# A change to a kernel

A Trainium2 kernel in Tile. Each change is traced through the code before it is run; then its result is given, and at the end why.

## The inputs

From the reference program:

~~~python
D_MODEL = 2048
BATCH = 1
SEQ = 256
DEPTH = 1
MIX_W = D_MODEL
DN_HEADS = 8
DN_HEAD_DIM = MIX_W // (2 * DN_HEADS)
DN_W = DN_HEADS * DN_HEAD_DIM
SB_HEADS = 8
SB_HEAD_DIM = MIX_W // (2 * SB_HEADS)
SB_W = SB_HEADS * SB_HEAD_DIM
CONV_K = 4
DN_CHUNK = 64
SB_BLOCK = 128
D_FF = ((8 * D_MODEL // 3 + 255) // 256) * 256
PLE_DIM = 256
RMS_EPS = 1e-6
L2_EPS = 1e-6
IN_SIZES = (DN_W, DN_W, DN_W, DN_W, DN_HEADS, DN_HEADS, SB_W, SB_W, SB_W)
IN_COLS = sum(IN_SIZES)
IN_SPLITS = tuple(int(s) for s in np.cumsum(IN_SIZES)[:-1])
kernel_name = "hybrid_deltanet_stickbreaking_macaron_block"
_drawn_inputs = setup_inputs
def setup_inputs(seed: int = 0) -> dict:
    key = jax.random.key(seed)
    ks = jax.random.split(key, 24)
    f32 = jnp.float32
    nrm = lambda k, shape, fan_in: jax.random.normal(k, shape, f32) * (fan_in ** -0.5)
    gain = lambda k, shape: 1.0 + 0.02 * jax.random.normal(k, shape, f32)
    dt = jnp.exp(jax.random.uniform(ks[20], (DEPTH, DN_HEADS), f32, np.log(1e-3), np.log(1e-1)))
    return {
        "x": jax.random.normal(ks[0], (BATCH, SEQ, D_MODEL), f32),
        "p": jax.random.normal(ks[1], (DEPTH, BATCH, SEQ, PLE_DIM), f32),
        "ffn1_norm": gain(ks[2], (DEPTH, D_MODEL)),
        "ffn1_w_gu": nrm(ks[3], (DEPTH, D_MODEL, 2 * D_FF), D_MODEL),
        "ffn1_w_down": nrm(ks[4], (DEPTH, D_FF, D_MODEL), D_FF),
        "mix_norm": gain(ks[5], (DEPTH, D_MODEL)),
        "w_in": nrm(ks[6], (DEPTH, D_MODEL, IN_COLS), D_MODEL),
        "dn_conv": nrm(ks[7], (DEPTH, CONV_K, 3 * DN_W), CONV_K),
        "dn_a_log": jnp.log(jax.random.uniform(ks[8], (DEPTH, DN_HEADS), f32, 1.0, 16.0)),
        "dn_dt_bias": dt + jnp.log(-jnp.expm1(-dt)),
        "dn_out_norm": gain(ks[9], (DEPTH, DN_HEAD_DIM)),
        "w_out": nrm(ks[10], (DEPTH, MIX_W, D_MODEL), MIX_W),
        "ffn2_norm": gain(ks[11], (DEPTH, D_MODEL)),
        "ffn2_w_gu": nrm(ks[12], (DEPTH, D_MODEL, 2 * D_FF), D_MODEL),
        "ffn2_w_down": nrm(ks[13], (DEPTH, D_FF, D_MODEL), D_FF),
        "ple_norm": gain(ks[14], (DEPTH, D_MODEL)),
        "ple_w_gate": nrm(ks[15], (DEPTH, D_MODEL, D_MODEL), D_MODEL),
        "ple_w_proj": nrm(ks[16], (DEPTH, PLE_DIM, D_MODEL), PLE_DIM),
        "final_norm": gain(ks[17], (D_MODEL,)),
    }
def setup_inputs(seed=0):
    import zlib
    import numpy as np
    out = dict(_drawn_inputs(seed))
    spreads = {}
    factors = {'ffn1_norm': 6.215,
     'mix_norm': 3.966,
     'dn_out_norm': 22.244,
     'ffn2_norm': 22.129,
     'ple_norm': 200.0,
     'final_norm': 22.538,
     'ple_w_gate': 30.872,
     'p': 8.0,
     'ple_w_proj': 8.0}
    for name, (base, spread) in spreads.items():
        noise = np.random.default_rng([zlib.crc32(name.encode()), seed]).standard_normal(out[name].shape)
        drawn = base * np.exp(spread * noise) if base else spread * noise
        out[name] = __import__('jax').numpy.asarray(drawn.astype(out[name].dtype))
    for name, factor in factors.items():
        out[name] = (out[name] * factor).astype(out[name].dtype)
    return out
~~~

## The kernel

This version passes the check below. Parts that the changes do not touch are left out, as marked.

~~~python
from contextlib import ExitStack
import numpy as np
import concourse.bass as bass
import concourse.tile as tile
from concourse import mybir
from concourse._compat import with_exitstack
from concourse.masks import make_identity
F32 = mybir.dt.float32
F32R = mybir.dt.float32r
AF = mybir.ActivationFunctionType
ALU = mybir.AluOpType
AX = mybir.AxisListType
P = 128
T = 256
D = 2048
DFF = 5632
NB = 512
KD = D // P
KF = DFF // P
H = 8
LEAD = 2
PARTS = ((0, 3), (3, 7), (7, 11))
NS = 4
NS_DOWN = tuple(3 if i1 - i0 == 4 else 2 for i0, i1 in PARTS)
W_IN_ORDER = (2, 0, 4, 3, 1, 5, 8, 10, 12, 9, 11, 13, 6, 7)
NS_BEHIND = 2
PLAIN = {"1": 2, "2": 1}
EPS = 1e-6
QSCALE = P ** -0.5
@with_exitstack
def block_kernel(ctx, tc, a, out):
    nc = tc.nc
    PSUM = bass.MemoryType.PSUM
    cp = ctx.enter_context(tc.tile_pool(name="cp", bufs=1))
    wp = ctx.enter_context(tc.tile_pool(name="wp", bufs=1))
    act = ctx.enter_context(tc.tile_pool(name="act", bufs=1))
    sm = ctx.enter_context(tc.tile_pool(name="sm", bufs=1))
    ps = ctx.enter_context(tc.tile_pool(name="ps", bufs=1, space=PSUM))
    def mm_ps(name):
        return ps.tile([P, NB], F32, tag="mm", name=name, bufs=4)
    def mx_ps(name):
        return ps.tile([P, NB], F32, tag="mx", name=name, bufs=4)
    lanes = Lanes(4)
    dr = ctx.enter_context(tc.tile_pool(name="dr", bufs=1, space=bass.MemoryType.DRAM))
    def weight_pair(src, pool=wp, bufs=3, parts=1):
        raw = wp.tile([P, 2, NB], F32, tag="raw", name="raw", bufs=4)
        hi = pool.tile([P, 2, NB], F32R, tag="whi", name="whi", bufs=bufs)
        lo = pool.tile([P, 2, NB], F32R, tag="wlo", name="wlo", bufs=bufs)
        for i in range(parts):
            j = slice(2 * i // parts, 2 * (i + 1) // parts)
            nc.sync.dma_start(out=raw[:, j, :], in_=src[:, j, :])
        for i in range(parts):
            j = slice(2 * i // parts, 2 * (i + 1) // parts)
            nc.scalar.copy(hi[:, j, :], raw[:, j, :])
            nc.vector.tensor_tensor(out=lo[:, j, :], in0=raw[:, j, :], in1=hi[:, j, :], op=ALU.subtract)
        return hi, lo
    order, split, done = [], [], [0, 0]
    def next_weights():
        ahead = max(1, min(LEAD, done[1] // 2))
        while done[0] < len(order):
            kind, src = order[done[0]]
            if kind != "load" and sum(k == kind for k, _ in split) > (ahead if kind == "pair" else 1):
                break
            done[0] += 1
            if kind == "load":
                src()
            elif kind == "sum":
                split.append((kind, next(src.sums)))
            else:
                split.append((kind, weight_pair(src, parts=2 if not done[1] and not split else 1)))
        done[1] += 1
        return split.pop(0)[1]
    def accumulate(outs, xs, nk):
        for g in range(nk // 2):
            whi, wlo = next_weights()
            for j in range(2):
                k = 2 * g + j
                xh, xl = xs(k)
                for t in range(2):
                    c = slice(t * P, (t + 1) * P)
# ... lines 81 to 83 left out
                    nc.tensor.matmul(outs[t], xl[:, c], whi[:, j, :], start=False, stop=sp)
            lanes.step()
    def products(ps_t, t, xs, ws, n):
        for g, (whi, wlo) in enumerate(ws):
            for j in range(2):
                k = 2 * g + j
                xh, xl = xs(k)
                c = slice(t * P, (t + 1) * P)
                nc.tensor.matmul(ps_t, xh[:, c], whi[:, j, n], start=k == 0, stop=False)
                nc.tensor.matmul(ps_t, xh[:, c], wlo[:, j, n], start=False, stop=False)
                nc.tensor.matmul(ps_t, xl[:, c], whi[:, j, n], start=False, stop=k == 2 * len(ws) - 1)
    zero = act.tile([P, NB], F32, tag="junk", name="zero", bufs=1)
    nc.vector.memset(zero[:, 0:P], 0.0)
    idle = mx_ps("idle")
    for _ in range(10):
        nc.tensor.matmul(idle[:, 0:P], zero[:, 0:P], zero[:, 0:P], start=True, stop=True)
    fill = sm.tile([P, 64], F32, tag="fill", name="fill")
    nc.gpsimd.memset(fill, 0.0)
    gains = cp.tile([P, 4, KD], F32, tag="gains", name="gains")
    nc.scalar.dma_start(out=gains, in_=a["gains"])
    h = act.tile([P, 2, D], F32, tag="h", name="h")
    ident = cp.tile([P, P], F32, tag="ident", name="ident")
    make_identity(nc, ident)
    mhalf = cp.tile([P, 2 * H], F32, tag="mhalf", name="mhalf")
    nc.vector.memset(mhalf, -0.5)
    warm = cp.tile([P, 16], F32, tag="warm", name="warm")
    nc.scalar.copy(warm, mhalf)
    def new_nT():
        hi = [act.tile([P, 4, T], F32R, tag="nTh", name="nTh", bufs=4) for _ in range(4)]
        lo = [act.tile([P, 4, T], F32R, tag="nTl", name="nTl", bufs=4) for _ in range(4)]
        return hi, lo
    def picker(hi, lo):
        return lambda k: (hi[k // 4][:, k % 4, :], lo[k // 4][:, k % 4, :])
    def split_scaled(hi, lo, src, gain):
        nc.scalar.activation(hi, src, AF.Copy, scale=gain)
        nc.vector.scalar_tensor_tensor(out=lo, in0=src, scalar=gain, in1=hi.bitcast(F32),
                                       op0=ALU.mult, op1=ALU.subtract)
    def transposed(src, dst=None):
        scr = dr.tile([P, 2, 4, P], F32, tag="scr", name="scr", bufs=2)
        tmp = [act.tile([P, 4, P], F32, tag="nat", name="tb", bufs=4) for _ in range(2)]
        for t in range(2):
            nc.vector.transpose(tmp[t].rearrange("p c (j x) -> p c j x", j=4),
                                src(t).rearrange("p (j c x) -> p c j x", j=4, c=4))
        yield
        for t in range(2):
            nc.sync.dma_start(out=scr[:, t], in_=tmp[t])
        yield
        if dst is None:
            dst = [act.tile([P, 4, P], F32, tag="nat", name="tT", bufs=4) for _ in range(2)]
        for c in range(4):
            part = slice(32 * c, 32 * c + 32)
            if isinstance(dst, list):
                for t in range(2):
                    nc.sync.dma_start(out=dst[t][part], in_=scr[:, t, c, :].rearrange("(q x) i -> x q i", q=4))
            else:
                nc.sync.dma_start(out=dst[part], in_=scr[:, :, c, :].rearrange("(q x) t i -> x t q i", q=4))
        yield
        yield
        return dst
    def norm_block_behind(nT, which, j, tmp):
        hi, lo = nT
        yield
        tT = tmp()
        yield from transposed(lambda t: h[:, t, block(j)], tT)
        for kk in range(4):
            split_scaled(*(n[j][:, kk, :].rearrange("p (t q y) -> p (t q) y", t=2, q=4) for n in (hi, lo)),
                         tT[:, :, :, 32 * kk:32 * kk + 32].rearrange("p t q y -> p (t q) y"),
                         gains[:, which, 4 * j + kk:4 * j + kk + 1])
            if kk == 1:
                yield
    def norm_block(nT, which, j, tmp, new=mx_ps):
        if j < 3:
            lanes.add(0, norm_block_behind(nT, which, j, tmp))
            return
        hi, lo = nT
        for kk in range(2):
            tr = new("tr_n")
# ... lines 161 to 169 left out
    def sumsq(stat, t, c, col):
        n = c.stop - c.start
        junk = act.tile([P, NB], F32, tag="junk", name="junk", bufs=1)
        nc.scalar.activation(junk[:, 0:n], h[:, t, c], AF.Square, accum_out=stat[:, t, col:col + 1])
    def block(j):
        return slice(j * NB, (j + 1) * NB)
    def new_stat():
        st = sm.tile([P, 2, 5], F32, tag="stat", name="stat", bufs=2)
        nc.vector.memset(st, 0.0)
        return st
    def rstd(stat, t=None):
        st, n = (stat, 2) if t is None else (stat[:, t:t + 1, :], 1)
        r = sm.tile([P, n], F32, tag="rstd", name="rstd", bufs=2)
        nc.vector.tensor_reduce(out=r, in_=st, axis=AX.X, op=ALU.add)
        nc.vector.tensor_scalar(out=r, in0=r, scalar1=1.0 / D, scalar2=EPS, op0=ALU.mult, op1=ALU.add)
        r2 = sm.tile([P, n], F32, tag="rstd2", name="rstd2", bufs=2)
        nc.gpsimd.tensor_tensor(out=r2, in0=r, in1=mhalf[:, 0:n], op=ALU.pow)
        return r2
    current, sides = [None], {}
    class Group:
        def __init__(self, kind, part, src, quarters, ns, bank, nb=0):
            self.kind, self.part, self.src, self.ns, self.nb, self.bank = kind, part, src, ns, nb, bank
            self.quarters, self.raw, self.first = quarters, {}, False
            self.last = part == len(PARTS) - 1
            self.banks = self.follower = None
            self.plain = [(b, g) for b in range(2) for g in range(ns, len(src[0]))]
            if kind == "dn" and nb == 0:
                self.plain.sort(key=lambda x: x[1] >= len(src[0]) - 2)
            elif kind == "behind":
                self.plain.sort(key=lambda x: x[1] // 2)
            self.sums = self.all_sums()
        def new_banks(self):
            new = mx_ps if self.bank else mm_ps
            self.banks = [new(x) for x in (("d0", "d1") * 2 if self.kind == "dn" else ("g0", "g1", "u0", "u1"))]
        def load(self, j, b):
            self.raw[j, b] = raw = current[0].tile([P, NS, NB], F32, tag=self.home[j, b], name="R")[:, 0:self.ns]
            self.queue.dma_start(out=raw, in_=self.quarters[b][j])
        def loads(self, last=None):
            free = [last.home[q] for q in ((0, 1), (1, 0), (1, 1), (0, 0))] if last else ["R0", "R1", "R2", "R3"]
            self.queue = nc.gpsimd if last else nc.sync
            use = (0, 0), (0, 1), (1, 1), (1, 0)
            self.home = dict(zip(use, free))
            return [("load", lambda q=q: self.load(*q)) for q in use]
        def all_sums(self):
            fp = current[0]
            def halved(j, b):
                w = self.raw[j, b]
                hi = fp.tile([P, NS, NB], F32R, tag="shi", name="shi", bufs=2)[:, 0:self.ns]
                lo = fp.tile([P, NS, NB], F32R, tag="slo", name="slo", bufs=2)[:, 0:self.ns]
                keep(nc.scalar.copy(hi, w))
                nc.vector.tensor_tensor(out=lo, in0=w, in1=hi, op=ALU.subtract)
                return hi, lo
            def keep(ins):
                return tc.keep_in_program_order(ins) if self.first == "2" else ins
            def add(x, y):
                keep(nc.vector.tensor_tensor(out=self.raw[x], in0=self.raw[x], in1=self.raw[y], op=ALU.add))
            def add_loaded(x, y):
                if self.first:
                    return add(x, y)
                nc.gpsimd.dma_start(out=self.raw[x], in_=self.quarters[y[1]][y[0]], accum_op=ALU.add)
# ... lines 230 to 239 left out
        def product(self, i):
# ... lines 241 to 244 left out
            whi, wlo = next_weights()
            for g in range(self.ns):
                xh, xl = sides[self.kind](i, g)
                st, sp = i < 4 and g == 0, i < 4 and g == self.ns - 1
                nc.tensor.matmul(out, xh, whi[:, g, :], start=st, stop=False, skip_group_check=True)
                nc.tensor.matmul(out, xh, wlo[:, g, :], start=False, stop=False, skip_group_check=True)
                nc.tensor.matmul(out, xl, whi[:, g, :], start=False, stop=sp, skip_group_check=True)
            def add(out, x, op):
                part = act.tile([P, NB], F32, tag="nat", name="part", bufs=4)
                nc.scalar.copy(part, x)
                nc.vector.tensor_tensor(out=out, in0=out, in1=part, op=op)
            if i == 2:
                add(c21, c11, ALU.add)
                add(c12, c21, ALU.subtract)
            elif i == 3:
                add(c21, c22, ALU.subtract)
                add(c22, c12, ALU.add)
    def plan(n):
        def sources(name, blk):
            q, pairs = a[name + "q"][blk], a[name][blk]
            return [q[:, :, g, :].rearrange("j p n -> p j n") for g in range(q.shape[2])] + \
                [pairs[g] for g in range(pairs.shape[0])], q
        groups = []
        for p, (i0, i1) in enumerate(PARTS):
            for i in range(i0, i1):
                plain = PLAIN[n]
                if i < plain:
                    src = [([a[f"w_gu{n}0"][2 * i + b][g] for g in range(KD // 2)], None) for b in range(2)]
                else:
                    src = [sources("w_gu" + n, 2 * (i - plain) + b) for b in range(2)]
                groups.append(Group("gu", p, [x[0] for x in src], [x[1] for x in src], NS if i >= plain else 0,
                                    len(groups) % 2))
            for nb in (0, 2):
                src = [sources(f"w_down{n}{p}", nb + b) for b in range(2)]
                groups.append(Group("dn", p, [x[0] for x in src], [x[1] for x in src], NS_DOWN[p], len(groups) % 2, nb))
        if n == "2":
            src = [sources("w_behind", b) for b in range(2)]
            groups.append(Group("behind", len(PARTS), [x[0] for x in src], [x[1] for x in src], NS_BEHIND,
                                len(groups) % 2))
        if n == "1":
            groups[0].plain.sort(key=lambda x: x[1])
        made, carried = [], []
        for i, group in enumerate(groups):
            group.follower = follower = groups[i + 1] if i + 1 < len(groups) else None
            after = groups[i + 2] if i + 2 < len(groups) else None
            n_plain = len(group.plain)
            at, loads, carried = [], {0: carried}, []
            if follower is not None and follower.ns:
                first = 8 if not group.ns else 4 if follower.kind == "behind" else \
                    1 if group.kind == follower.kind else 2
                at = [min(first + j, n_plain - 1) for j in range(7)]
                if not group.ns:
                    follower.first = n
                    loads.setdefault(max(at[0] - 5, 0), []).extend(follower.loads())
                if after is not None and after.ns:
                    *three, last = after.loads(follower)
                    for x, one in zip((4, 5, 6), three):
                        loads.setdefault(at[x], []).append(one)
                    carried = [last]
            todo = []
            for j, (b, g) in enumerate(group.plain):
                todo.append(("plain", (b, g)))
                order.append(("pair", group.src[b][g]))
                if group.kind == "behind" and g == KD // 2 - 1:
                    order.append(("pair", a["w_pp"][b]))
                for x in range(7):
                    if at and at[x] == j:
                        todo.append(("seventh", x))
                        order.append(("sum", follower))
                order.extend(loads.get(j, []))
            made.append((group, todo))
        return made
    ffn_plan = {"1": plan("1")}
    order += [("pair", a["w_in"][blk][g]) for blk in W_IN_ORDER for g in range(KD // 2)]
    order += [("pair", a["w_out"][nb][g]) for nb in range(4) for g in range(KD // 2)]
    ffn_plan["2"] = plan("2")
    order += [("pair", a["w_pg"][2][g]) for g in range(KD // 2)] + [("pair", a["w_pp"][2])]
    order.append(("pair", a["w_pp"][3]))
    def halves(kind, his, los, ns, wait=0):
        for _ in range(wait):
            yield
        fp = current[0]
        sh = fp.tile([P, NS, 2, 2, P], F32R, tag="Sh", name="Sh")
        sl = fp.tile([P, NS, 2, 2, P], F32R, tag="Sl", name="Sl")
        def side(i, g):
            if i in (0, 4, 6):
                k, t = 2 * (g % 2) + (i > 0), i // 6
                c = slice(t * P, (t + 1) * P)
                return his[g // 2][:, k, c], los[g // 2][:, k, c]
            j, t = {1: (1, 1), 2: (0, 0), 3: (0, 1), 5: (1, 0)}[i]
            return sh[:, g, j, t, :], sl[:, g, j, t, :]
        sides[kind] = side
        for g0 in range(0, ns, 2):
            n = min(2, ns - g0)
            hi, lo = his[g0 // 2], los[g0 // 2]
            keep = lambda ins: ins
            if g0 and n == 1:
                keep = tc.keep_in_program_order
                yield
            if n == 2:
                x = fp.tile([P, 2 * NB], F32, tag="sil", name="S")
            else:
                x = act.tile([P, NB], F32, tag="nat", name="S", bufs=4)
            keep(nc.vector.tensor_tensor(out=x, in0=hi[:, 0:2 * n].bitcast(F32).rearrange("p k x -> p (k x)"),
                                         in1=lo[:, 0:2 * n].bitcast(F32).rearrange("p k x -> p (k x)"), op=ALU.add))
            xv = x.rearrange("p (g j t y) -> p g j t y", g=n, j=2, t=2)
            a11, a12, a21, a22 = (xv[:, :, j, t, :] for t in range(2) for j in range(2))
            for o, y, z, op in ((a22, a21, a22, ALU.subtract), (a21, a21, a11, ALU.subtract),
                                (a11, a22, a11, ALU.subtract), (a12, a11, a12, ALU.add)):
                nc.vector.tensor_tensor(out=o, in0=y, in1=z, op=op)
            sx = [y[:, g0:g0 + n].rearrange("p g j t y -> p (g j t y)") for y in (sh, sl)]
            nc.scalar.copy(sx[0], x)
            nc.vector.tensor_tensor(out=sx[1], in0=x, in1=sx[0], op=ALU.subtract)
            yield
    def ffn(n, nT, r, scale, next_norm, stat):
        xs = picker(*nT)
        late = callable(r)
        with tc.tile_pool(name="ffn", bufs=1) as fp:
            hTh, hTl = [], []
            def down_input(u, sil, th, tl, last):
                queue, keep = (nc.sync, lambda x: x) if last else (nc.scalar, tc.keep_in_program_order)
                for t in range(2):
                    nc.vector.scalar_tensor_tensor(out=sil[:, t, :], in0=u[t], scalar=r[:, t:t + 1], in1=sil[:, t, :],
                                                   op0=ALU.mult, op1=ALU.mult)
                yield
                tb = fp.tile([P, 4, 2, P], F32, tag="tT", name="tb")
                for t in range(2):
                    nc.vector.transpose(tb[:, :, t].rearrange("p c (j x) -> p c j x", j=4),
                                        sil[:, t, :].rearrange("p (j c x) -> p c j x", j=4, c=4))
                if not last:
                    yield
                scr = dr.tile([P, 4, 2, P], F32, tag="scr2", name="scr2", bufs=2)
                keep(queue.dma_start(out=scr, in_=tb))
                for _ in range(2):
                    yield
                tT = fp.tile([P, 4, 2, P], F32, tag="tT", name="tT")
                for c in range(4):
                    keep(queue.dma_start(out=tT[32 * c:32 * c + 32].rearrange("x q t i -> x q (t i)"),
                                         in_=scr[:, c].rearrange("(q x) t i -> x q (t i)", q=4)))
                for _ in range(last or 8):
                    yield
                for t in range(2):
                    hi, lo = (x[:, :, t * P:(t + 1) * P].rearrange("p j (q y) -> p q j y", q=4) for x in (th, tl))
                    tv = tT[:, :, t].rearrange("p q (j y) -> p q j y", j=4)
                    keep(nc.scalar.copy(hi, tv))
                    keep(nc.vector.tensor_tensor(out=lo, in0=tv, in1=hi, op=ALU.subtract))
            def gated(g):
                sil = fp.tile([P, 2, NB], F32, tag="sil", name="sil")
                for t in range(2):
                    nc.scalar.activation(sil[:, t, :], g[t], AF.Silu, scale=r[:, t:t + 1])
                return sil
            nxt = None
            current[0] = fp
            lanes.add(1, halves("gu", *nT, NS, 6 if late else 0))
            for group, todo in ffn_plan[n]:
                if group.kind == "behind":
                    break
                dn = group.kind == "dn"
                i0 = PARTS[group.part][0]
                if dn and group.nb and not group.last:
                    lanes.add(1, halves("gu", *nT, NS))
                elif dn and group.nb and group.follower:
                    lanes.add(1, halves("behind", *nxt, NS_BEHIND, 4))
                elif not dn and group.follower.kind == "dn":
                    lanes.add(1, halves("dn", hTh[i0:], hTl[i0:], NS_DOWN[group.part]))
                if dn and group.last and nxt is None:
                    nxt = new_nT()
                if group.banks is None:
                    group.new_banks()
                for kind, one in todo:
                    if kind == "seventh":
                        group.follower.product(one)
                        continue
                    b, g = one
                    whi, wlo = next_weights()
                    for j in range(2):
                        k = 2 * g + j
                        xh, xl = picker(hTh, hTl)(2 * PARTS[group.part][0] * 2 + k) if dn else xs(k)
                        st, sp = not group.ns and k == 0, k == 2 * len(group.src[b]) - 1
                        for t in range(2):
                            c = slice(t * P, (t + 1) * P)
# ... lines 426 to 428 left out
                            nc.tensor.matmul(out, xl[:, c], whi[:, j, :], start=False, stop=sp, skip_group_check=True)
                    lanes.step()
                    if g < len(group.src[b]) - 1:
                        continue
                    outs = group.banks[2 * b:2 * b + 2]
                    if dn:
                        nb = group.nb + b
                        for t in range(2):
                            hb = h[:, t, block(nb)]
                            nc.vector.scalar_tensor_tensor(out=hb, in0=outs[t], scalar=scale, in1=hb,
                                                           op0=ALU.mult, op1=ALU.add)
                            if group.last:
                                sumsq(stat, t, block(nb), nb)
                        if group.last:
                            norm_block(nxt, next_norm, nb, lambda: fp.tile([P, 2, 4, P], F32, tag="tT", name="tT"),
                                       mm_ps if group.follower or n == "2" else mx_ps)
                            lanes.advance(0)
                    elif b == 0:
                        if not late:
                            sil = gated(outs)
                    else:
                        if late:
                            r = r()
                            sil = gated(group.banks[0:2])
                            late = False
                        th = fp.tile([P, 4, T], F32R, tag="hTh", name="hTh", bufs=max(i1 - i0 for i0, i1 in PARTS))
                        tl = fp.tile([P, 4, T], F32R, tag="hTl", name="hTl", bufs=max(i1 - i0 for i0, i1 in PARTS))
                        hTh.append(th)
                        hTl.append(tl)
                        i0, i1 = PARTS[group.part]
                        last = (3 if i1 - i0 == 4 else 2) if len(hTh) == i1 else 0
                        gen = down_input(outs, sil, th, tl, last)
                        next(gen)
                        lanes.finish(0)
                        lanes.add(0, gen)
                        if last:
                            lanes.advance(0)
        return nxt
    nT = new_nT()
    def load_x(k0):
        xp = act.tile([P, 2, T], F32, tag="nat", name="xT", bufs=4)
        if k0 == 0:
            nc.sync.dma_start(out=xp[:, 0, :], in_=a["xT"][:, 0, :])
            nc.scalar.dma_start(out=xp[:, 1, :], in_=a["xT"][:, 1, :])
        else:
            nc.sync.dma_start(out=xp, in_=a["xT"][:, k0:k0 + 2, :])
        for k in (k0, k0 + 1):
            split_scaled(nT[0][k // 4][:, k % 4, :], nT[1][k // 4][:, k % 4, :], xp[:, k - k0, :],
                         gains[:, 0, k:k + 1])
    stat = new_stat()
    r_first = []
    def first_loads():
        todo = [(t, j) for t in range(2) for j in range(4)]
        xs_at = {2 * k - 1 if k < 4 else k + 3: 2 * k for k in range(1, KD // 2)}
        for i in range(1, 16):
            if i in xs_at:
                load_x(xs_at[i])
            if 5 <= i < 13:
                t, j = todo[i - 5]
                nc.sync.dma_start(out=h[:, t, block(j)], in_=a["x"][t * P:(t + 1) * P, block(j)])
            if 7 <= i < 15:
                t, j = todo[i - 7]
                sumsq(stat, t, block(j), j)
            yield
        r_first.append(rstd(stat))
    load_x(0)
    lanes.add(0, first_loads())
    def r1():
        lanes.drain()
        return r_first[0]
    stat2 = new_stat()
    nT = ffn("1", nT, r1, 0.5, 1, stat2)
    stat = stat2
    r = rstd(stat)
    stat = new_stat()
    nT = mixer(tc, nc, a, act, mm_ps, mx_ps, accumulate, picker, new_nT, norm_block, sumsq, block, lanes, transposed,
               nT, r, h, stat, ident, mhalf)
    r = rstd(stat)
    stat = new_stat()
    nT = ffn("2", nT, r, 0.5, 3, stat)
    r = rstd(stat)
    with tc.tile_pool(name="fin", bufs=1) as fp:
        fg = fp.tile([P, D], F32, tag="fg", name="fg")
        nc.scalar.dma_start(out=fg, in_=a["final_norm"].broadcast_to([P, D]))
        ph = fp.tile([P, 2, T], F32R, tag="ph", name="ph")
        pl = fp.tile([P, 2, T], F32R, tag="pl", name="pl")
        def split_p():
            pT = act.tile([P, 2, T], F32, tag="nat", name="pT", bufs=4)
            nc.sync.dma_start(out=pT, in_=a["pT"])
            for _ in range(3):
                yield
            nc.scalar.copy(ph, pT)
            nc.vector.tensor_tensor(out=pl, in0=pT, in1=ph, op=ALU.subtract)
        lanes.add(2, split_p())
        stat = new_stat()
        hf = fp.tile([P, 2, D], F32, tag="hf", name="hf")
        xs = picker(*nT)
        def gated(e, gt, c, t, col):
            n = c.stop - c.start
            s = act.tile([P, NB], F32, tag="nat", name="sg", bufs=4)[:, 0:n]
            nc.scalar.activation(s, gt, AF.Sigmoid, scale=r[:, t:t + 1])
            nc.vector.tensor_tensor(out=s, in0=e, in1=s, op=ALU.mult)
            nc.vector.tensor_tensor(out=h[:, t, c], in0=h[:, t, c], in1=s, op=ALU.add)
            sumsq(stat, t, c, col)
            nc.vector.tensor_tensor(out=hf[:, t, c], in0=h[:, t, c], in1=fg[:, c], op=ALU.mult)
        def embed(new):
            e = [new("e") for _ in range(2)]
            accumulate(e, lambda k: (ph[:, k, :], pl[:, k, :]), 2)
            return e
        group, todo = ffn_plan["2"][-1]
        for _, (nb, g) in todo:
            whi, wlo = next_weights()
            for j in range(2):
                k = 2 * g + j
                xh, xl = xs(k)
                for t in range(2):
                    c = slice(t * P, (t + 1) * P)
                    gt, sp = group.banks[2 * nb + t], k == KD - 1
                    nc.tensor.matmul(gt, xh[:, c], whi[:, j, :], start=False, stop=False, skip_group_check=True)
                    nc.tensor.matmul(gt, xh[:, c], wlo[:, j, :], start=False, stop=False, skip_group_check=True)
                    nc.tensor.matmul(gt, xl[:, c], whi[:, j, :], start=False, stop=sp, skip_group_check=True)
            lanes.step()
            if g == KD // 2 - 1:
                e = embed(mm_ps)
                for t in range(2):
                    gated(e[t], group.banks[2 * nb + t], block(nb), t, nb)
        gt = [mm_ps("gt") for _ in range(2)]
        accumulate(gt, xs, KD)
        e = embed(mx_ps)
        for t in range(2):
            gated(e[t], gt[t], block(2), t, 2)
        e = embed(mx_ps)
        ws = [weight_pair(a["w_pg"][3][g], fp, KD // 2) for g in range(KD // 2)]
        for t in range(2):
            n = NB >> t
            for i in range(NB // n):
                gt = mm_ps("gt")[:, 0:n]
                products(gt, t, xs, ws, slice(i * n, (i + 1) * n))
                gated(e[t][:, i * n:(i + 1) * n], gt, slice(3 * NB + i * n, 3 * NB + (i + 1) * n), t, 3 + i)
            rt = rstd(stat, t)
            for j in range(4):
# ... lines 570 to 572 left out
                else:
                    nc.vector.tensor_scalar(out=hf[:, t, c], in0=hf[:, t, c], scalar1=rt, scalar2=None, op0=ALU.mult)
                queue = nc.sync if j % 2 else nc.scalar
                queue.dma_start(out=out[t * P:(t + 1) * P, c], in_=hf[:, t, c])
class Lanes:
    def __init__(self, n):
        self.q = [[] for _ in range(n)]
    def add(self, lane, gen):
        self.q[lane].append(gen)
    def advance(self, lane):
        if self.q[lane]:
            try:
                next(self.q[lane][0])
            except StopIteration:
                self.q[lane].pop(0)
    def step(self):
        for lane in range(len(self.q)):
            self.advance(lane)
    def finish(self, lane):
        while self.q[lane]:
            self.advance(lane)
    def drain(self):
        while any(self.q):
            self.step()
def mixer(tc, nc, a, act, mm_ps, mx_ps, accumulate, picker, new_nT, norm_block, sumsq, block, lanes, transposed,
          nT, r, h, stat, ident, mhalf):
    xs = picker(*nT)
    C64 = P // 2
    CONV, CHAIN, STICK, SYSTEM = 0, 1, 2, 3
    blocks = list(W_IN_ORDER)
    with tc.tile_pool(name="mix", bufs=1) as mp, \
            tc.tile_pool(name="dram", bufs=1, space=bass.MemoryType.DRAM) as dp:
        one = mp.tile([P, 1], F32, tag="one", name="one")
        nc.gpsimd.memset(one, 1.0)
        tri = mp.tile([P, P], F32, tag="tri", name="tri")
# ... lines 608 to 611 left out
        conv = mp.tile([P, 3 * H, 4], F32, tag="conv", name="conv")
        nc.scalar.dma_start(out=conv, in_=a["conv"])
        onorm = mp.tile([P, P], F32, tag="onorm", name="onorm")
        nc.scalar.dma_start(out=onorm, in_=a["dn_out_norm"].broadcast_to([P, P]))
        alog = mp.tile([P, H], F32, tag="alog", name="alog")
        nc.scalar.dma_start(out=alog, in_=a["a_log"].broadcast_to([P, H]))
        dtb = mp.tile([P, H], F32, tag="dtb", name="dtb")
        nc.scalar.dma_start(out=dtb, in_=a["dt_bias"].broadcast_to([P, H]))
        Z = mp.tile([P, H, P], F32, tag="Z", name="Z")
        nc.gpsimd.memset(Z, 0.0)
        X = mp.tile([P, H, C64], F32, tag="X", name="X")
        nc.gpsimd.memset(X, 0.0)
        def natural(blk):
            assert blk == blocks.pop(0)
            o = [mm_ps("pj") for _ in range(2)]
            accumulate(o, xs, KD)
            return o
        def to_sbuf(o, dst=None):
            res = []
            for t in range(2):
                s = dst[t] if dst else act.tile([P, NB], F32, tag="nat", name="nat", bufs=4)
                nc.scalar.activation(s, o[t], AF.Copy, scale=r[:, t:t + 1])
                res.append(s)
            return res
        def transpose_pair(nat, pr):
            tr = mx_ps("tr_p")
            for q in range(2):
                for t in range(2):
                    nc.tensor.transpose(tr[:, q * T + t * P:q * T + (t + 1) * P],
                                        nat[t][:, (2 * pr + q) * P:(2 * pr + q + 1) * P], ident)
            return tr
        def transpose4(name, src):
            tr = mx_ps(name)
            for c in range(4):
                nc.tensor.transpose(tr[:, c * P:(c + 1) * P], src(c), ident)
            return tr
        def bc(x):
            return x.rearrange("p (c o) -> p c o", o=1).broadcast_to([P, 4, P])
        def v3(x):
            return x.rearrange("p (c e) -> p c e", c=4)
        def s2(name):
            return mp.tile([P, NB], F32, tag="s2", name=name, bufs=4)
        def w4(name, dt=F32):
            return mp.tile([P, 4 * T], dt, tag="w4", name=name, bufs=6)
        def small(name):
            return mp.tile([P, 2, H], F32, tag=name, name=name)
        xa, beta, nbeta, g, tmp = small("xa"), small("beta"), small("nbeta"), small("g"), small("tmp")
        sB, eG, eT = small("sB"), small("eG"), small("eT")
        cs = mp.tile([P, 3, 2, H], F32, tag="cs", name="cs")
        gc, g1, g2 = cs[:, 0], cs[:, 1], cs[:, 2]
        decayed = []
        def decay_and_beta():
            wab = mp.tile([P, KD, 16], F32, tag="sol", name="wabr")
# ... lines 665 to 667 left out
            wpads = [mp.tile([P, 4, P], F32R, tag="s2", name="wpad", bufs=4) for _ in range(2)]
# ... lines 669 to 671 left out
            for n in range(KD // 4 + 1):
                for k in range(max(4 * n - 4, 0), 4 * n):
                    xh, xl = xs(k)
                    w = wpads[k // 4 % 2][:, k % 4, :]
                    nc.tensor.matmul(abT_ps[:, 0:T], w, xh, start=k == 0, stop=False)
                    nc.tensor.matmul(abT_ps[:, 0:T], w, xl, start=False, stop=k == KD - 1)
                if n < KD // 4:
                    w, ws = wpads[n % 2], wab[:, 4 * n:4 * n + 4, :]
                    nc.scalar.copy(w[:, :, 0:16], ws)
                    nc.vector.tensor_tensor(out=w[:, :, 32:48], in0=ws, in1=w[:, :, 0:16].bitcast(F32),
                                            op=ALU.subtract)
                yield
                if n < KD // 4:
# ... lines 685 to 691 left out
            ab = mp.tile([P, 2, 16], F32, tag="ab", name="ab")
            for t in range(2):
# ... lines 694 to 697 left out
                nc.scalar.activation(beta[:, t, :], ab[:, t, 8:16], AF.Sigmoid, scale=r[:, t:t + 1])
            nc.vector.tensor_scalar(out=nbeta, in0=beta, scalar1=-1.0, scalar2=None, op0=ALU.mult)
            yield
            nc.vector.scalar_tensor_tensor(out=tmp, in0=xa, scalar=-1.0, in1=xa, op0=ALU.mult, op1=ALU.max)
            nc.scalar.activation(tmp, tmp, AF.Exp, scale=-1.0)
            ea = mp.tile([P, H], F32, tag="ea", name="ea")
# ... lines 704 to 720 left out
            nc.vector.tensor_copy(sB, gc)
            nc.vector.tensor_tensor(out=sB[0:C64], in0=gc[0:C64], in1=g1[0:C64], op=ALU.subtract)
            nc.vector.tensor_copy(eG, gc)
            nc.vector.tensor_tensor(out=eG[C64:P], in0=gc[C64:P], in1=g1[C64:P], op=ALU.add)
            nc.scalar.activation(eG, eG, AF.Exp)
            nc.vector.tensor_tensor(out=eT, in0=g2, in1=sB, op=ALU.subtract)
            nc.scalar.activation(eT, eT, AF.Exp)
            decayed.append(True)
            yield
        fill = mp.tile([P, 88], F32, tag="fill", name="fill")
        nc.gpsimd.memset(fill, 0.0)
        knq = [[mp.tile([P, 4, 2, P], F32, tag="kq", name="knq", bufs=4) for _ in range(2)] for _ in range(2)]
        kdec = [mp.tile([P, NB], F32, tag="kd", name="kdec", bufs=2) for _ in range(2)]
        vn_ = [w4("v").rearrange("p (t x) -> p t x", t=2) for _ in range(2)]
        rq = [mp.tile([P, 8], F32, tag="rq", name="rq", bufs=2) for _ in range(2)]
        ready = [0, 0]
        def rnorm(tr, ss, t):
            for c in range(4):
                junk = act.tile([P, NB], F32, tag="junk", name="junk", bufs=1)
                nc.scalar.activation(junk[:, 0:P], tr[:, c * P:(c + 1) * P], AF.Square,
                                     accum_out=ss[:, t * 4 + c:t * 4 + c + 1])
        def inv_sqrt(ss, dst):
            nc.vector.tensor_scalar(out=dst, in0=ss, scalar1=EPS, scalar2=None, op0=ALU.add)
            nc.gpsimd.tensor_tensor(out=dst, in0=dst, in1=mhalf[:, 0:8], op=ALU.pow)
        def conv_silu(nat, part, hg):
            y = mp.tile([P, 4 * T + P], F32, tag="cT", name="cT", bufs=4)[:, 0:4 * T]
# ... lines 747 to 758 left out
            if part == 0:
                yv = y.rearrange("p (c t x) -> p c t x", c=4, t=2)
                for t in range(2):
                    nc.scalar.activation(knq[hg][t][:, :, 1, :], yv[:, :, t, :], AF.Silu)
                src = lambda c, t: knq[hg][t][:, c, 1, :]
            else:
                nc.scalar.activation(y, y, AF.Silu)
# ... lines 766 to 773 left out
            else:
                ss = mp.tile([P, 8], F32, tag="ss", name="ss", bufs=2)
# ... lines 776 to 795 left out
        def dn_block(part, hg):
            nat = to_sbuf(natural(2 * part + hg))
            lanes.add(CONV, conv_silu(nat, part, hg))
        o_nat = [mp.tile([P, 2, NB], F32, tag="onat", name="onat", bufs=2) for _ in range(2)]
        systems, solved, chain_done = {}, [False, False], [False, False]
        def system(hg):
# ... lines 802 to 819 left out
            AT = w4("AT").rearrange("p (t c i) -> p t c i", t=2, c=4)
# ... lines 821 to 834 left out
            N = dec.rearrange("p t c i -> p (t c) i")
            sc = dp.tile([H, 4, 32, 32], F32, tag="sc", name="sc", bufs=2)
# ... lines 837 to 841 left out
            L = mp.tile([P, 4 * T], F32, tag="lt", name="L")
            nc.sync.dma_start(out=L, in_=sc.rearrange("x b j i -> (x b) (j i)")
                              .rearrange("q (o n) -> q o n", o=1).broadcast_to([32, 4, 1024]))
            sol = mp.tile([P, 8, 32], F32, tag="sol", name="sol")
# ... lines 846 to 849 left out
        def chain(hg):
# ... lines 851 to 857 left out
            for i in range(1, 32):
                pm = mp.tile([P, 8, 32], F32, tag="pm", name="pm")
# ... lines 860 to 864 left out
            sc2 = dp.tile([H, 4, 32, 32], F32, tag="sc2", name="sc2", bufs=2)
# ... lines 866 to 906 left out
            def each(pst, lhs, rhs):
                for c in range(4):
                    cc = slice(c * P, (c + 1) * P)
                    nc.tensor.matmul(pst[:, cc], lhs(c), rhs[:, cc], start=True, stop=True)
# ... lines 911 to 917 left out
            S = s2("S")
# ... lines 919 to 925 left out
            R = s2("R")
# ... lines 927 to 940 left out
            coef = mp.tile([P, 8], F32, tag="coef", name="coef", bufs=2)
# ... lines 942 to 960 left out
        def sb_transposed(nat, dst, part, hg):
            if part == 0:
                parts = yield from transposed(lambda t: nat[t])
                qv = dst.rearrange("p (c t q y) -> p t q c y", c=4, t=2, q=4)
                for t in range(2):
                    nc.scalar.copy(qv[:, t], parts[t].rearrange("p q (c y) -> p q c y", c=4))
            else:
                yield from transposed(lambda t: nat[t], dst.rearrange("p (t q x) -> p t q x", t=2, q=4))
            sb_ready[hg] += 1
        def sb_block(part, hg):
            full = mp.tile([P, 4 * T], F32, tag="sb", name="sb", bufs=6)
            o = natural(8 + 2 * part + hg)
            (sq, sk, sv)[part].append(full)
            if part < 2:
                lanes.add(CONV, sb_transposed(to_sbuf(o), full, part, hg))
            else:
                to_sbuf(o, [full[:, t * NB:(t + 1) * NB] for t in range(2)])
                sb_ready[hg] += 1
        sbT = ([], [])
        def stick_a(hd):
# ... lines 981 to 986 left out
            st = mp.tile([P, 3, P + T], F32, tag="cT", name="st", bufs=4)
# ... lines 988 to 1001 left out
        def stick_b(st):
            at = mx_ps("at")
            for b in range(3):
                nc.tensor.transpose(at[:, b * P:(b + 1) * P], st[:, 0, b * P:(b + 1) * P], ident)
            nc.scalar.copy(st[:, 1], at[:, 0:P + T])
        def stick_c(hd, st):
            hg, c = hd // 4, hd % 4
            aT = st[:, 1]
            o = mx_ps("so")
            nc.tensor.matmul(o[:, 0:T], sv[hg][:, c * P:(c + 1) * P], aT[:, 0:T], start=True, stop=False)
            nc.tensor.matmul(o[:, P:T], sv[hg][:, NB + c * P:NB + (c + 1) * P], aT[:, T:T + P], start=False, stop=True)
            hi, lo = sbT[0][hg][:, c, :], sbT[1][hg][:, c, :]
            nc.scalar.copy(hi, o[:, 0:T])
            nc.vector.tensor_tensor(out=lo, in0=o[:, 0:T], in1=hi, op=ALU.subtract)
        def stick():
            while not chain_done[0] or 1 not in systems:
                yield
            for part in range(2):
                sbT[part].append(mp.tile([P, 4, T], F32R, tag="kq", name="sbT", bufs=4))
# ... lines 1021 to 1034 left out
        def gate(y, hg):
# ... lines 1036 to 1039 left out
            yT = mp.tile([P, 4 * T + P], F32, tag="cT", name="yT", bufs=4)[:, 0:4 * T] \
                .rearrange("p (t q x) -> p t q x", t=2, q=4)
            yield from transposed(lambda t: y[t], yT)
            if hg == 0:
                th, tl = (mp.tile([P, 4 * T], F32R, tag="sb", name="dnT", bufs=6)
                          .rearrange("p (c x) -> p c x", c=4) for _ in range(2))
            else:
                th, tl = (mp.tile([P, 4, T], F32R, tag="kq", name="dnT", bufs=4) for _ in range(2))
# ... lines 1048 to 1064 left out
        for hg in range(2):
            zp = natural(6 + hg)
            y = [act.tile([P, NB], F32, tag="nat", name="zg", bufs=4) for _ in range(2)]
# ... lines 1068 to 1071 left out
        def pick(k):
            oT, hg = ((dnT, 0), (sbT, 0), (sbT, 1), (dnT, 1))[k // 4]
            while len(oT[0]) <= hg or oT is sbT and lanes.q[STICK]:
                lanes.step()
            return oT[0][hg][:, k % 4, :], oT[1][hg][:, k % 4, :]
        for nb in range(4):
# ... lines 1078 to 1083 left out
            norm_block(nxt, 2, nb, lambda: mp.tile([P, 4 * T + P], F32, tag="cT", name="tT", bufs=4)[:, 0:4 * T]
                       .rearrange("p (t q x) -> p t q x", t=2, q=4))
    return nxt
def _blocks(w, cols=NB):
    k, n = w.shape
    return np.ascontiguousarray(w.reshape(k // 256, 2, P, n // cols, cols).transpose(3, 0, 2, 1, 4))
def _parted(m, name, b, ns):
    m[name + "q"] = np.ascontiguousarray(b[:, :ns].transpose(0, 3, 2, 1, 4))
    m[name] = np.ascontiguousarray(b[:, ns:])
# ... lines 1093 to 1102 left out
        nb = DFF // NB
# ... lines 1104 to 1107 left out
        for p, (i0, i1) in enumerate(PARTS):
# ... lines 1109 to 1125 left out
def kernel(**inputs):
# ... lines 1127 to 1130 left out
    for name, v in _layout(inputs).items():
        arrays[f"in_{name}"] = v
        aps[name] = nc.dram_tensor(f"in_{name}", v.shape, mybir.dt.from_np(v.dtype), kind="ExternalInput").ap()
    out = nc.dram_tensor("out_dram", (T, D), F32, kind="ExternalOutput").ap()
# ... lines 1135 to 1139 left out
~~~

## The check

Each version is built for the chip and then run in the instruction-level simulator with its race detector on. The run must end, and the outputs must be finite and agree with the reference within bounds. A version can fail by a data race, a semaphore race, a deadlock, NaN or inf, wrong values, a read of memory that it has not written, or a refusal by the build. The simulator fills memory that was never written with NaN and refuses most reads of bytes that still belong to an earlier tile. Tile gives a tile its slot at its first write; tiles of one tag take their slots in the order in which the code first writes them, while other ready work may be reordered; a deadlock over slots is found when the kernel is built.

## Change 1, to the kernel above

~~~diff
--- before.py
+++ after.py
@@ -21,7 +21,7 @@
 LEAD = 2
 PARTS = ((0, 3), (3, 7), (7, 11))
 NS = 4
-NS_DOWN = tuple(3 if i1 - i0 == 4 else 2 for i0, i1 in PARTS)
+NS_DOWN = (2, 4, 3)
 W_IN_ORDER = (2, 0, 4, 3, 1, 5, 8, 10, 12, 9, 11, 13, 6, 7)
 NS_BEHIND = 2
 PLAIN = {"1": 2, "2": 1}
@@ -276,7 +276,8 @@
                                     len(groups) % 2))
             for nb in (0, 2):
                 src = [sources(f"w_down{n}{p}", nb + b) for b in range(2)]
-                groups.append(Group("dn", p, [x[0] for x in src], [x[1] for x in src], NS_DOWN[p], len(groups) % 2, nb))
+                groups.append(Group("dn", p, [x[0] for x in src], [x[1] for x in src], NS_DOWN[p],
+                                    len(groups) % 2, nb))
         if n == "2":
             src = [sources("w_behind", b) for b in range(2)]
             groups.append(Group("behind", len(PARTS), [x[0] for x in src], [x[1] for x in src], NS_BEHIND,
@@ -320,20 +321,28 @@
     ffn_plan["2"] = plan("2")
     order += [("pair", a["w_pg"][2][g]) for g in range(KD // 2)] + [("pair", a["w_pp"][2])]
     order.append(("pair", a["w_pp"][3]))
-    def halves(kind, his, los, ns, wait=0):
-        for _ in range(wait):
-            yield
-        fp = current[0]
-        sh = fp.tile([P, NS, 2, 2, P], F32R, tag="Sh", name="Sh")
-        sl = fp.tile([P, NS, 2, 2, P], F32R, tag="Sl", name="Sl")
+    def new_sides(kind, his, los):
+        sh, sl = [current[0].tile([P, 4, NS, P], F32R, tag=x, name=x) for x in ("Sh", "Sl")]
         def side(i, g):
             if i in (0, 4, 6):
                 k, t = 2 * (g % 2) + (i > 0), i // 6
                 c = slice(t * P, (t + 1) * P)
                 return his[g // 2][:, k, c], los[g // 2][:, k, c]
-            j, t = {1: (1, 1), 2: (0, 0), 3: (0, 1), 5: (1, 0)}[i]
-            return sh[:, g, j, t, :], sl[:, g, j, t, :]
+            jt = {1: 3, 2: 0, 3: 1, 5: 2}[i]
+            return sh[:, jt, g, :], sl[:, jt, g, :]
         sides[kind] = side
+        return sh, sl
+    def kept_sides(his, los, copy):
+        yield
+        both = new_sides("gu", his, los)
+        for jt in (3, 0, 1, 2):
+            for i in range(2):
+                nc.sync.dma_start(out=both[i][:, jt].bitcast(F32), in_=copy[:, i, jt])
+    def halves(kind, his, los, ns, wait=0, copy=None):
+        for _ in range(wait):
+            yield
+        fp = current[0]
+        both = new_sides(kind, his, los)
         for g0 in range(0, ns, 2):
             n = min(2, ns - g0)
             hi, lo = his[g0 // 2], los[g0 // 2]
@@ -352,10 +361,16 @@
             for o, y, z, op in ((a22, a21, a22, ALU.subtract), (a21, a21, a11, ALU.subtract),
                                 (a11, a22, a11, ALU.subtract), (a12, a11, a12, ALU.add)):
                 nc.vector.tensor_tensor(out=o, in0=y, in1=z, op=op)
-            sx = [y[:, g0:g0 + n].rearrange("p g j t y -> p (g j t y)") for y in (sh, sl)]
-            nc.scalar.copy(sx[0], x)
-            nc.vector.tensor_tensor(out=sx[1], in0=x, in1=sx[0], op=ALU.subtract)
-            yield
+            xs = x.rearrange("p (g c y) -> p c g y", g=n, c=4)
+            sx = [y[:, :, g0:g0 + n, :] for y in both]
+            nc.scalar.copy(sx[0], xs)
+            nc.vector.tensor_tensor(out=sx[1], in0=xs, in1=sx[0], op=ALU.subtract)
+            yield
+        if copy is not None:
+            for _ in range(4):
+                yield
+            for i in range(2):
+                nc.sync.dma_start(out=copy[:, i], in_=both[i].bitcast(F32))
     def ffn(n, nT, r, scale, next_norm, stat):
         xs = picker(*nT)
         late = callable(r)
@@ -395,14 +410,15 @@
                 return sil
             nxt = None
             current[0] = fp
-            lanes.add(1, halves("gu", *nT, NS, 6 if late else 0))
+            copy = dr.tile([P, 2, 4, NS, P], F32, tag="sides", name="sides", bufs=2)
+            lanes.add(1, halves("gu", *nT, NS, 6 if late else 0, copy))
             for group, todo in ffn_plan[n]:
                 if group.kind == "behind":
                     break
                 dn = group.kind == "dn"
                 i0 = PARTS[group.part][0]
                 if dn and group.nb and not group.last:
-                    lanes.add(1, halves("gu", *nT, NS))
+                    lanes.add(1, kept_sides(*nT, copy))
                 elif dn and group.nb and group.follower:
                     lanes.add(1, halves("behind", *nxt, NS_BEHIND, 4))
                 elif not dn and group.follower.kind == "dn":
~~~

### Trace

1. The hunks, in order.
 - `NS_DOWN = (2, 4, 3)`: was (2, 3, 3). Only part 1 (i = 3..6) moves, from 3 to 4 fast pairs per down block.
 - The `Group("dn", ...)` line is only wrapped.
 - `new_sides` now allocates `Sh`/`Sl` as `[P, 4, NS, P]` and registers `side`, with `jt` 3, 0, 1, 2 for i = 1, 2, 3, 5.
 - `kept_sides` is new: one yield, then eight `nc.sync` DMAs from the DRAM tile `copy` into `Sh`/`Sl`.
 - `halves` gets `copy`, writes the new layout, and four yields later stores both tiles to DRAM.
 - `ffn` makes `copy` (tag "sides", bufs 2), passes it to the first `halves`, and replaces the later `halves("gu")` by `kept_sides`.

2. Side layout. The old `sh[:, g, j, t, :]` with (j, t) = (1,1), (0,0), (0,1), (1,0) becomes index 2j + t = 3, 0, 1, 2. The dict gives exactly those. `x` is written as "p (g j t y)", and `x.rearrange("p (g c y) -> p c g y", g=n, c=4)` has c = 2j + t. For n = 2 the shape is [128, 4, 2, 128] on both sides; for n = 1 it is [128, 4, 1, 128]. The local `xs` in `halves` shadows nothing that `halves` reads. This matches the old values.

3. Copy shapes and bytes. `copy[:, i]` is [128, 4, 4, 128] and `both[i]` is the same. `copy[:, i, jt]` is [128, 4, 128], as is `both[i][:, jt]`. `bitcast(F32)` keeps 4 bytes and no cast is asked of the sync queue. `Sh` stays at 4*4*128*4 = 8192 bytes per partition, as before. No growth in SBUF.

4. Is `copy` written in program order before it is read? In ffn 1 the `halves` lane has 6 waits, 2 yields for the two g0 trips, and 4 more, so the store falls in the 13th step. Group 0 has `ns` 0 and 16 plain pairs, hence 16 steps. In ffn 2 the store falls in the 7th step. The first `kept_sides` comes at the nb = 2 down group of part 0, much later. Lane 1 is a list served from its head, so `halves("dn")` cannot overtake the store. The reload is ordered by Tile's tracking of the DRAM tile. No fault here.

5. Are the reloaded sides written before `product(1)` of the following gu group? In the down group nb = 2, `first` is 2, so `at` starts 2, 3. `kept_sides` yields on step 1 and writes on step 2. `product(1)` follows plain trip 3, after step 4. The last reader of the dn sides is a product in the nb = 0 group, where all seven `("seventh", x)` of the nb = 2 group are placed. The new `Sh` tile is therefore created after its predecessor's last use.

6. `NS_DOWN[1] = 4` in `halves("dn", hTh[3:], ...)`. It is added at the start of group i = 6, when `hTh` has tiles 0..5, so `hTh[3:]` has three. g0 = 0 uses tile 3 and g0 = 2 uses tile 4 in full (n = 2). Tile 4's split was forced by `lanes.finish(0)` at the end of group i = 5. So both inputs exist. The second `x` now takes tag "sil" rather than "nat"; it is created in step 2, while `gated` makes its own only when b = 0 ends after the fourth plain pair. The earlier `sil` is read by the transposes in step 1, lane 0 before lane 1. No overlap in order.

7. Weights of part 1. `src` has 2048/256 = 8 pairs, 4 as quarters and 4 plain. `R`, `shi`, `slo` hold `NS` = 4, so `[:, 0:4]` fits. Whether `_layout` packs by `NS_DOWN` lies in left-out lines; not judged.

8. Plain order of the down group, part 1, nb = 0. `self.plain` is (b, g) for g in 4..7, 8 entries. The sort key is `x[1] >= 6`, giving (0,4), (0,5), (1,4), (1,5), (0,6), (0,7), (1,6), (1,7). With ns = 3 it was (0,3), (0,4), (0,5), (1,3), (1,4), (1,5), then (0,6). So the first pair with g = 6 moves from trip 6 to trip 4.

9. Which tile does (0,6) read? `picker(hTh, hTl)(2 * PARTS[1][0] * 2 + k)` with k = 12 gives 12 + 12 = 24, and 24 // 4 = 6: `hTh[6]`, the output of the last gu group. Is it written by trip 4? For it, `last` = 3, because i1 - i0 is 4 and `len(hTh) == 7`. The generator goes as follows.
 - `next(gen)`: the two multiplications, first yield.
 - `lanes.finish(0)` clears the older ones; the add; `lanes.advance(0)`: `tb`, transposes, no yield since `last` is true, the `scr` DMA, first yield of `range(2)`.
 - Step after trip 0: second yield of `range(2)`.
 - Step after trip 1: the `tT` DMAs, first yield of `range(last)`.
 - Step after trip 2: second.
 - Step after trip 3: third.
 - Step after trip 4: `nc.scalar.copy(hi, tv)` and the subtraction into `lo`.
 The matmuls of trip 4 are emitted before that last step. They name `hTh[6]` and `hTl[6]`, which no earlier instruction has written.

10. Does anything else advance lane 0 between? The loop calls `lanes.step()` once per plain pair. "seventh" entries go to `product`, whose printed lines contain none; the four left-out lines precede `next_weights()`, and that function has none either. `lanes.finish(0)` runs only on a gu group's end, and the other `lanes.advance(0)` only for `group.last`. The count stands. Control with part 0: `last` = 2, split in the step after trip 3, first late pair (0,4) of ns = 2, six pairs, at trip 4: just in time. Part 2: ns = 3, first late pair at trip 6, split after trip 4: in time. The old part 1 was the same as part 2. Only the new 4 breaks it.

11. Consequence. Tile draws its dependencies from the code's order, so the matmul gets no wait on the split; the later write is at most made to wait for the read. The tile has no contents at that moment. The `hTh` tag has 4 slots, so the bytes either belong to `hTh[2]` or are nobody's. This happens on every schedule, first in ffn 1.

12. Weighing. The new DRAM copy and the layout are consistent. The certain fault is the read of `hTh[6]`/`hTl[6]` before their first write, in trip 4 of part 1's first down group. The simulator should refuse or flag that read; a builder refusal of a read from a tile with no slot is the next possibility. The forecast is a read of data not yet written.

Verdict before the run: it reads memory that it has not written, or goes out of bounds (chance of passing: 4 in 100).

### Result

The version read memory that it had not written, or went out of bounds.

~~~text
RuntimeError: Attempt to read data for sbuf tensor hTh_3011 (id: 535) accessed memory that's potentially conflicting with
  - hTh_1241 (line 470, id: 233)
~~~

## Trying a fix

Steps 8 to 10 found it: `hTh_3011` is `hTh[6]`, named by trip 4's matmuls one `lanes.step()` before its split, while its bytes still carry `hTh_1241`, an earlier tile of the tag, likely `hTh[2]`. Steps 8 to 10 apart, the fix makes the delay `last` follow `NS_DOWN` in place of the part's width; part 1 then gets 2.

~~~diff
--- before.py
+++ after.py
@@ -473,5 +473,5 @@
                         hTl.append(tl)
                         i0, i1 = PARTS[group.part]
-                        last = (3 if i1 - i0 == 4 else 2) if len(hTh) == i1 else 0
+                        last = (3 if NS_DOWN[group.part] == 3 else 2) if len(hTh) == i1 else 0
                         gen = down_input(outs, sil, th, tl, last)
                         next(gen)
~~~

Part 1 now emits its `tT` loads after trip 1 and its split after trip 3, so trip 4's `(0, 6)` names written tiles in both ffns. Parts 0 and 2 keep delays 2 and 3. The count has no trip to spare, as in part 0. What remains is whatever the first fault hid: the `sides` copy and reload, the second `sil` tile in `halves`, and the packing of four quarters in left-out lines. The printed orders look sound, so passing is likely. Chance of passing: 83 in 100.

The patched version passed the check.

The run confirms that a `last` of 2 for part 1 puts the split of `hTh[6]` before trip 4's read. It does not show that `hTh_1241` is `hTh[2]`, which the cause calls only likely; the patched version was not run on a chip. The patch cures the fault and keeps the whole change. It gives up one `lanes.step()` between the `tT` loads and the split. An extra `lanes.advance(0)` for part 1 could do the same.

## Why change 1 failed

The deciding rule is stated under "The check": a tile gets its slot at its first write, and the simulator refuses most reads of bytes that still belong to an earlier tile.

In the passing kernel, ns = 3 put part 1's first late pair at trip 6, while the split came in the step after trip 4; that margin protected these lines.

By the code, a chip (not run) would be harmed: the matmuls would multiply bytes that are not this tile's activations.

The trace in hindsight. The forecast was right, and steps 8 and 9 decided it; both hold, as do the controls for parts 0 and 2 in step 10. The result settles step 12's doubt between a builder refusal and a refused read. It fits step 11's guess about `hTh[2]`, though the message gives no list position. "First in ffn 1" follows code order, but the ids do not prove it. Step 7 left the packing in `_layout` open, and step 10 also leaned on unprinted lines of `product`. The patched version's pass, with `_layout` untouched, bears the packing out under the simulator. The count of step 10 is borne out by the two runs together: the version with a `last` of 3 was refused, and the one with a `last` of 2 passed.

To carry over. When a change moves more of a block's pairs to the fast path, or otherwise shortens the plain list ahead of its sorted late pairs, recount the trip at which the first late pair reads the newest tile against the step in which the staggered generator first writes it.
